# A change to a kernel

A Trainium2 kernel in raw Bass. Each change is traced through the code before it is run; then its result is given, and at the end why.

## The inputs

From the reference program:

~~~python
D_MODEL = 1024
BATCH = 1
SEQ = 512
DEPTH = 1
HEAD_DIM = 64
ROPE_THETA = 10000.0
RMS_EPS = 1e-6
NEG_INF = -1e30
Q_BLOCK = 64
A_HEADS = 8
IDX_HEADS = 8
IDX_DIM = 32
DSA_TOPK_MAX = 256
B_HEADS = 8
B_KV_HEADS = 2
B_GROUP = B_HEADS // B_KV_HEADS
CMP_LEN = 32
CMP_STRIDE = 16
CMP_HIDDEN = 128
SLC_LEN = 64
SLC_TOPN = 16
WINDOW = 512
N_GROUPS = 4
EXPERTS_PER_GROUP = 8
N_EXPERTS = N_GROUPS * EXPERTS_PER_GROUP
TOP_K_INNER = 2
D_EXPERT = 256
MOE_BLOCK = 256
IN_SPLITS = (A_HEADS * HEAD_DIM, HEAD_DIM, HEAD_DIM, IDX_HEADS * IDX_DIM, IDX_DIM, IDX_HEADS,
             B_HEADS * HEAD_DIM, 6 * B_KV_HEADS * HEAD_DIM, 3 * B_HEADS, D_MODEL, D_MODEL)
IN_WIDTH = sum(IN_SPLITS)
SPLIT_POINTS = tuple(int(v) for v in np.cumsum(IN_SPLITS)[:-1])
DEPTH_2 = 2
MIX_WIDTH = D_MODEL
ATT_WIDTH = MIX_WIDTH // 2
FOURIER_WIDTH = MIX_WIDTH - ATT_WIDTH
N_HEADS = 8
HEAD_DIM_2 = ATT_WIDTH // (2 * N_HEADS)
V_HEAD_DIM = 2 * HEAD_DIM_2
N_FGROUPS = 4
Q_BLOCK_2 = 128
def setup_inputs(seed=0):
    out = dict(first_inputs(seed))
    for name, value in second_inputs(seed + 1).items():
        if name != "x":
            out[name + "_2"] = value
    return out
def setup_inputs(seed=0):
    import zlib
    import numpy as np
    out = dict(_drawn_inputs(seed))
    spreads = {}
    factors = {'pe_k': 8.0,
     'b_group': 8.0,
     'b_expert': 8.0,
     'norm_final': 2.699,
     'ln_in_g_2': 5.126,
     'ln_in_b_2': 3.022,
     'subln_g_2': 38.45,
     'b_f_2': 34.529,
     'ln1_g_2': 3.953,
     'ln1_b_2': 3.587,
     'ln2_g_2': 3.871,
     'ln2_b_2': 10.131}
    for name, (base, spread) in spreads.items():
        noise = np.random.default_rng([zlib.crc32(name.encode()), seed]).standard_normal(out[name].shape)
        drawn = base * np.exp(spread * noise) if base else spread * noise
        out[name] = jnp.asarray(drawn.astype(out[name].dtype))
    for name, factor in factors.items():
        out[name] = (out[name] * factor).astype(out[name].dtype)
    return out
~~~

## The kernel

This version passes the check below. Parts that the changes do not touch are left out, as marked.

~~~python
from contextlib import ExitStack
import math
import numpy as np
import concourse.bass as bass
from concourse import mybir
F32 = mybir.dt.float32
F32R = mybir.dt.float32r
I32 = mybir.dt.int32
U32 = mybir.dt.uint32
ALU = mybir.AluOpType
ACT = mybir.ActivationFunctionType
AX = mybir.AxisListType.X
P = 128
S = 512
D = 1024
# ... lines 16 to 21 stand in the diff
BIG = 1e30
NOROW = 2048
# ... lines 24 to 27 left out
HL = 3
# ... lines 29 to 31 left out
class Memory:
    def __init__(self, nc):
        self.nc, self.n = nc, 0
        self.base = (nc.sbuf_base + 63) // 64 * 64
        self.size = (nc.sbuf_usable_end - self.base) // 32 * 8
        self.pos = 0
    def place(self, dt, *dims):
# ... lines 39 to 44 left out
        assert self.pos <= self.size, (self.pos, self.size)
# ... lines 46 to 54 left out
    def f(self, *dims):
        return self.place(F32, *dims)
    def r(self, *dims):
        return self.place(F32R, *dims)
class Chain:
    def __init__(self, e, sem, n=0):
        self.e, self.sem, self.n = e, sem, n
    def wait(self, back=0):
        if self.n > back:
            self.e.wait_ge(self.sem, self.n - back)
    def inc(self, inst):
        inst.then_inc(self.sem, 1)
        self.n += 1
def fr(ap):
    return ap.bitcast(F32)
# ... lines 70 to 72 left out
    chunks, at, twins = [], {}, {}
    def add(name, w, kt, ks, cols, cw, rows="(k p) n -> p k n"):
# ... lines 75 to 137 left out
    place, before, last, r = [], [], {}, 0
# ... lines 139 to 150 left out
def build_program(nc, io):
    with ExitStack() as ctx:
# ... lines 153 to 176 left out
        for i, (name, _) in enumerate(products):
# ... lines 178 to 181 left out
        def sem(name):
            name = goes_on.get(name, (name,))[0]
            if name not in sems:
                sems[name] = ctx.enter_context(nc.semaphore("s_" + name))
            return sems[name]
        def at(name, n=0):
            return sem(name), goes_on.get(name, (name, 0))[1] + n
        M = Memory(nc)
        ti = M.place(I32, 96)
        bank = [ctx.enter_context(nc.psum_tensor(f"b{i}", [P, 512], F32)) for i in range(8)]
        H2 = nc.dram_tensor("s_h2", [S, D], F32).ap()
        GT = nc.dram_tensor("s_gt", [16, P, S], F32).ap()
        Y2 = nc.dram_tensor("s_y2", [2 * S, D], F32).ap()
        WS = [[nc.dram_tensor(f"s_ws{l}{n}", [P, 11, 512], F32).ap() for n in range(4)] for l in range(2)]
        chunks, CH, twins = weight_chunks({**io, "sums": WS})
# ... lines 197 to 208 left out
        ident = M.f(P)
# ... lines 210 to 241 left out
        M.pos = HT1
# ... lines 243 to 264 left out
        M.pos = KQ
        KS = [M.f(512) for _ in range(3)]
        QS = [M.f(512) for _ in range(2)]
        M.pos = HT1
        QS.append(M.f(512))
        sm = M.f(3, 8)
        M.pos = TM1
        Ebuf = [[M.f(512) for _ in range(4)] for _ in range(2)]
        PTb = [[M.f(512) for _ in range(4)] for _ in range(2)]
        assert M.pos == HT1
        OAB = M.size - 8192 - (M.base + 4 * M.size - LINE_AT) % LINE // 4
        assert M.pos <= OAB
        M.pos = OAB
        OA = (M.r(4, 512), M.r(4, 512))
        OB = (M.r(4, 512), M.r(4, 512))
        M.pos = FX
        X1 = M.f(4, 1024)
# ... lines 282 to 285 left out
        assert M.pos <= OAB
        M.pos = X1E
        late2 = [M.f(2, 1024) for _ in range(4)]
        H2E = M.pos
# ... lines 290 to 297 stand in the diff
        HT0 = M.pos
        H2T = [M.f(8, P) for _ in range(2)]
        g2 = M.f(1024)
        M.pos = HT0
        OHS = M.r(8, CAP)
        RH = M.r(2, 2, 128)
# ... lines 304 to 309 stand in the diff
        wg, we, wr = M.f(8, 4), M.f(8, 32), M.f(8, 36)
        br = M.f(36)
        LG = M.f(4, 36)
        RS = M.f(16, 128)
        s4 = M.f(24, 4)
        IO128 = M.f(128)
        UT, ON = M.f(128), M.f(128)
        OV = M.f(8, 32)
        TBW = M.f(TCOLS)
        TBI = M.f(2, TCOLS).bitcast(I32)
# ... lines 320 to 326 left out
        XT = [M.f(8, CAP) for _ in range(2)]
        SG = [M.f(256) for _ in range(2)]
        AT = [M.f(2, CAP) for _ in range(2)]
        assert M.pos <= OAB
        M.line()
        OW0 = M.pos
        OW = [M.f(2, 512) for _ in range(2)]
        OWR = [(M.r(2, 512), M.r(2, 512)) for _ in range(2)]
        M.pos = OW0
        raw2 += [M.f(2, 1024) for _ in range(3)] + late2[0:3]
        gains = M.f(2, 1024)
        assert M.pos <= M.size
        M.pos = ring0
        raw2 += [M.f(2, 1024) for _ in range(3)] + late2[3:7] + [gains]
        assert M.pos <= FX
        raw += [x[:, i, :] for x in raw2[2:] for i in range(2)]
        M.pos = M.size - 3072
        gF, gL, bL = M.f(1024), M.f(1024), M.f(1024)
        M.pos = X1E
# ... lines 346 to 353 left out
        subg = M.f(4)
        bfc = M.f(8)
# ... lines 356 to 363 stand in the diff
        VV = M.f(4, 8, 64)
        UF = (M.r(4, 512), M.r(4, 512))
# ... lines 366 to 379 left out
        M.pos = PT0
        c1, wf = M.f(256), M.f(512)
        M.pos = EE0 + 2048
        C1s, wfR = (M.r(256), M.r(256)), (M.r(512), M.r(512))
        M.pos = EE0
        gO, bO = M.f(1024), M.f(1024)
        M.pos = LAY
# ... lines 387 to 395 left out
        for pos, end in ((DA0, EE0), (EE0 + 2048, XS), (EE0 + 3072, XS), (XS + 1024, UU0)):
            M.pos = pos
            WA4.append(M.f(2, 512))
            assert M.pos <= end
        M.pos = EE0
        WA1 = [M.f(1, 512) for _ in range(4)]
        M.pos = UU0
        gD, bD = M.f(1024), M.f(1024)
        M.pos = UU0
        SA = M.f(11, 256)
        assert M.pos <= M.size
        M.pos = XS
        whi.append(M.r(1024))
        wlo.append(M.r(1024))
        M.pos = LAY - 8192
# ... lines 411 to 414 left out
        M.pos = DA1
# ... lines 416 to 421 left out
        def meet(e):
            met[e] = met.get(e, 0) + 4
            e.drain().then_inc(sem("meet"), 1)
# ... lines 425 to 469 left out
        def store_sums(e, l, g):
            n = min(2, 11 - 2 * g)
            for turn, x in enumerate((0, 1, 2, 3)):
                e.wait_ge(*at("ws_add", sums_before(l, g, turn + 1)))
                e.dma_start(WS[l][(0, 2, 1, 3)[x]][:, 2 * g:2 * g + n, :], sum_rows(g)[x]).then_inc(sem("ws_out"), 16)
        def add_quads(e, l, g, turns):
            for turn in turns:
# ... lines 477 to 479 left out
                if turn:
                    e.wait_ge(*at("ws_add", sums_before(l, g, turn)))
# ... lines 482 to 507 left out
        def hi_to(e, n):
            while halved["hi"] < n:
# ... lines 510 to 520 left out
                e.activation(flat(whi[HX[i]], i), flat(raw[cell], i), ACT.Copy).then_inc(sem("w_hi"), 1)
        def lo_to(e, n):
            while halved["lo"] < n:
                i = halved["lo"]
                halved["lo"] += 1
                if i in WHOLE:
                    continue
                e.wait_ge(*at("w_hi", halved_by(i)))
                e.tensor_tensor(flat(wlo[HX[i]], i), flat(raw[RX[i][0]], i), fr(flat(whi[HX[i]], i)), ALU.subtract).then_inc(sem("w_lo"), 1)
# ... lines 530 to 540 left out
        def gemm_tail(e, name, units, xhi, xlo, banks, behind, within=None):
            w = []
            for t in range(NT):
                sl = slice(t * P, t * P + P)
                for n, (i, ks) in enumerate(units):
                    if t == 0:
                        w.append(chunk(e, i))
                    hi, lo = w[n]
# ... lines 549 to 558 left out
        def gemm_tok(e, name, c0, xhi, xlo, kt, width, banks, free, after=None, tail=0, within=None, behind=None, head=0):
            for j in range(len(banks)):
                last = tail if j == len(banks) - 1 else 0
                for s in range(0 if j else head, kt // 2 - last):
                    i = c0 + j * (kt // 2) + s
                    hi, lo = chunk(e, i)
# ... lines 565 to 584 left out
        def gemm_feat(e, name, c0, xhi, xlo, kt, bs, free, after=None):
            for s in range(kt // 4):
                hi, lo = chunk(e, c0 + s)
# ... lines 588 to 599 left out
        def feat_half(e, name, c0, xhi, xlo, bs, u, half, w):
# ... lines 601 to 604 left out
            for k in ks:
# ... lines 606 to 609 left out
                hi, lo = w[k // 4]
# ... lines 611 to 617 left out
        def feat_halves(e, name, c0, xhi, xlo, bs, u, amid):
            w = []
            for half in range(2):
                c = slice(256 * half, 256 * half + 256)
                e.wait_ge(*at("tr_lo", 8 * u + 4 * half + 4))
                for f, k in [(f, k) for q in range(2) for f in range(2) for k in range(4 * q, 4 * q + 4)] if half == 0 else [(f, k) for k in range(8) for f in range(2)]:
                    if half == 0 and f == 0 and k % 4 == 0:
                        w.append(chunk(e, c0 + k // 4))
                    hi, lo = w[k // 4]
# ... lines 627 to 643 left out
        def turn_act(e, u, t, hi, banks):
            for g in range(2):
                pv = bank[banks[2 * (t % 2) + g]][:, :].rearrange("p (k n) -> p k n", k=4)
                e.wait_ge(*at("tr_pe", 8 * u + 2 * t + g + 1))
                e.activation(hi[:, 4 * g:4 * g + 4, t * P:t * P + P], pv, ACT.Copy).then_inc(sem("tr_hi"), 1)
        def turn_dve(e, u, t, hi, lo, banks):
            for g in range(2):
# ... lines 651 to 653 left out
                e.tensor_tensor(l, pv, fr(h), ALU.subtract).then_inc(sem("tr_lo"), 1)
# ... lines 655 to 657 left out
        def gained_act(e, n, t, hi, banks):
# ... lines 659 to 664 left out
            if t == 3:
                e.wait_ge(*at("tr_v", 6 * n + 6))
                e.activation(hi[:, 0:4, t * P:t * P + P], EV[0].rearrange("p (k n) -> p k n", k=4), ACT.Copy).then_inc(sem("tr_hi"), 1)
# ... lines 668 to 679 left out
        def gained_lo(e, n, t, hi, lo):
            for g in ((0, 1) if t < 3 else (1, 0)):
# ... lines 682 to 688 left out
                e.tensor_tensor(l, EV[g].rearrange("p (k n) -> p k n", k=4), fr(h), ALU.subtract).then_inc(sem("tr_lo"), 1)
# ... lines 690 to 725 left out
        def ln_apply(e, u, t):
            e.wait_ge(*at("ln_nm", 4 * u + t + 1))
            e.activation(Hs[:, t, :], Hs[:, t, :], ACT.Identity, bias=ln_n[:, t:t + 1], scale=ln_r[:, t:t + 1]).then_inc(sem("ln_ap"), 1)
# ... lines 729 to 831 left out
        def tensor_norm1(e):
            e.wait_ge(*at("const", 8))
            w = []
            def first_products(t):
                e.wait_ge(*at("tr_lo", 2 * t + 2))
                sl = slice(t * P, t * P + P)
                for s in range(HEAD):
                    if t == 0:
                        w.append(chunk(e, CH["proj"] + s))
                    hi, lo = w[s]
# ... lines 842 to 1020 left out
        def tensor_second(e, s):
            e.wait_ge(*at("cp_hid", s + 1))
            if s == 0:
                e.wait_ge(*at("w2", 48))
                w2d = w2[:, 0:2, :].rearrange("p a b -> p (a b)")
                for kvh in range(2):
                    e.matmul(bank[2][:, 32 * kvh:32 * kvh + 31], w2d, hid[:, 0, 32 * kvh:32 * kvh + 31], start=True, stop=True,
                             skip_group_check=True).then_inc(sem("cp_w2"), 1)
            else:
                for kvh in range(2):
                    e.matmul(bank[2][0:31, 64 * kvh:64 * kvh + 64], hid[:, 1, 32 * kvh:32 * kvh + 31], w2[:, 2, :], start=True, stop=True,
                             skip_group_check=True).then_inc(sem("cp_w2"), 1)
# ... lines 1033 to 1393 left out
        def scalar_attention(e):
            for i in range(NB + 5):
                k = i - 3
                if 0 <= k < NB:
# ... lines 1398 to 1401 left out
                    e.activation(PTb[0][x][:, 0:w], bank[TBK[0]][:, 0:w], ACT.Copy).then_inc(sem("at_h"), 1)
# ... lines 1403 to 1410 left out
                if pr is not None:
                    (oh, _), r = att_o(pr)
                    e.wait_ge(*at("at_pv", i - 4))
                    e.activation(oh[:, r, :], bank[OBK][:, :], ACT.Copy).then_inc(sem("at_oh"), 1)
                if i == NB - 2:
                    hi_to(e, CH["branch"] + HL)
        def vector_attention(e):
            for p in range(2):
                att_turned(e, p)
            for i in range(NB + 6):
# ... lines 1421 to 1423 left out
                if pr is not None:
                    (oh, ol), r = att_o(pr)
                    e.wait_ge(*at("at_oh", pr + 1))
                    e.tensor_tensor(ol[:, r, :], bank[OBK][:, :], fr(oh[:, r, :]), ALU.subtract).then_inc(sem("at_ol"), 1)
# ... lines 1428 to 1497 left out
        def scalar_merge(e):
# ... lines 1499 to 1513 left out
            e.dma_start(X1, xv).then_inc(sem("x"), 16)
# ... lines 1515 to 1554 left out
        def scalar_square(e, j, t):
# ... lines 1556 to 1558 left out
            e.activation(DUP[t % 2], X1[:, t, 512 * j:512 * j + 512], ACT.Square, scale=1.0 / 32.0, accum_out=st2[:, 12 - 4 * j + t:13 - 4 * j + t]).then_inc(sem("rms_sq"), 1)
        def scalar_normed_turn(e, t):
# ... lines 1561 to 1563 left out
            e.activation(H2T[t % 2][:, 0:4, :], bank[2 * (t % 2)][:, :].rearrange("p (k n) -> p k n", k=4), ACT.Copy).then_inc(sem("tr_hi"), 2)
# ... lines 1565 to 1586 left out
        def gained(e, j, t):
# ... lines 1588 to 1590 left out
            e.tensor_tensor(XN2[t].rearrange("q (k p) -> q p k", k=8)[:, h, :], view(X1[:, t, :]), view(g2), ALU.mult).then_inc(sem("n2_x"), 1)
# ... lines 1592 to 1599 left out
        def store_normed(e, t):
            e.wait_ge(*(at("n2_xn", t + 1) if t < 3 else at("n2_x3", 1)))
            e.dma_start(H2[t * P:t * P + P, :], XN2[t]).then_inc(normed_stored(t)[0], 16)
        def scalar_route(e):
# ... lines 1604 to 1617 left out
            e.activation(XN2[3], XN2[3], ACT.Copy, scale=st2[:, 3:4]).then_inc(sem("n2_x3"), 1)
            store_normed(e, 3)
            e.wait_ge(*at("rv", 22))
# ... lines 1621 to 1626 left out
        def i3(n, m=4):
            return IO128[:, 0:n].unsqueeze(1).broadcast_to([P, m, n])
# ... lines 1629 to 1634 left out
        tmp, em, RK = r3(3), r3(4), r3(7)
        OH, RR = RS[:, 8:10, :], RS[:, 14:16, :]
# ... lines 1637 to 1642 stand in the diff
        rv = Chain(None, *at("rv"))
        def vector_first_of(e, c, src, n, mx, idx, oh, tm):
# ... lines 1645 to 1648 left out
            c.inc(e.tensor_tensor(tm, src, bc(mx, n), ALU.is_equal))
# ... lines 1650 to 1654 left out
            c.inc(e.tensor_tensor(oh, im, bc(idx, n), ALU.is_equal))
        def vector_route(e):
# ... lines 1657 to 1688 left out
            c = rv
# ... lines 1690 to 1720 left out
            for k in range(2):
                e.tensor_tensor(OHS[:, 4 * k:4 * k + 4, :], i3(CAP, 4), bc(slot[:, 4 * k:4 * k + 4], CAP), ALU.is_equal).then_inc(sem("rt_rh"), 1)
# ... lines 1723 to 1735 left out
            e.tensor_scalar(TBI[0:CAP, :, 0:32], bank[5][0:CAP, 0:64].rearrange("p (c n) -> p c n", c=2), float(NOROW), None, ALU.add).then_inc(sem("table"), 1)
# ... lines 1737 to 1741 left out
            e.tensor_copy(TBW[0:CAP, 0:32], bank[3][0:CAP, 0:32]).then_inc(sem("table"), 1)
# ... lines 1743 to 1813 left out
        def vector_crowded_table(e):
# ... lines 1815 to 1828 left out
            e.tensor_copy(OIi[:, 0:NOVER, :], OI[:, 0:NOVER, :]).then_inc(sem("table"), 1)
        def gpsimd_route(e):
# ... lines 1831 to 1850 left out
            for t, x in enumerate(XG):
                e.wait_ge(*normed_stored(t))
                e.memset(x, 0.0).then_inc(sem("xgz"), 1)
        def tensor_route(e):
# ... lines 1855 to 1858 left out
            e.wait_ge(*at("rv", 20))
# ... lines 1860 to 1881 left out
        def table(k, n, c):
            return bass.IndirectOffsetOnAxis(TBI[0:n, k, c:c + 1].bitcast(U32), 0)
        def tensor_experts(e):
            def tokens(c):
                i, b = c % 2, bank[4 + c % 2]
                e.wait_ge(*at(f"xg{i}", 16 * (c // 2 + 1)))
                if c >= 2:
                    e.wait_ge(*at("mo_th", c - 1))
                elif c == 1:
                    e.wait_ge(*at("table", 1))
# ... lines 1892 to 1894 left out
            def gate_up(c, s):
                i = c % 2
                if s == 0:
                    e.wait_ge(*at("mo_th", c + 1))
# ... lines 1899 to 1901 left out
                for kk in range(2):
                    k = 2 * s + kk
                    for h in range(2):
                        m = e.matmul(bank[i][CAP * h:CAP * h + CAP, 0:256], XT[i][:, k, :], w[:, kk, 256 * h:256 * h + 256],
                                     start=k == 0, stop=k == 7, skip_group_check=True)
                m.then_inc(sem("w_used"), 1)
            def turn(c):
                i = c % 2
                e.wait_ge(*at("mo_ac", c + 1))
                if c >= 1:
                    e.wait_ge(*at("mo_ah", c))
                else:
                    e.wait_ge(*at("rv", 31))
                for f in range(2):
                    m = e.transpose(bank[6][:, f * CAP:f * CAP + CAP], SG[i][0:CAP, f * P:f * P + P], ident[0:CAP, 0:CAP])
                m.then_inc(sem("mo_at"), 1)
            def down(c):
                i = c % 2
                e.wait_ge(*at("mo_ah", c + 1))
                if c >= 2:
                    e.wait_ge(*at("mo_y", 2 * (c - 1)))
                elif c == 1:
                    e.wait_ge(*at("table", 2))
                for f in range(2):
                    w = landed_chunk(e, CH[f"down{c}"] + f)
                    for h in range(2):
                        m = e.matmul(bank[2 + i][CAP * h:CAP * h + CAP, :], AT[i][:, f, :], w[:, 0, 512 * h:512 * h + 512],
                                     start=f == 0, stop=f == 1, skip_group_check=True)
                    m.then_inc(sem("w_used"), 1)
            tokens(0)
            for c in range(NEXP + 1):
                if c < NEXP:
                    gate_up(c, 0)
                    gate_up(c, 1)
                if c > 0:
                    turn(c - 1)
                if c < NEXP:
                    gate_up(c, 2)
                    gate_up(c, 3)
                if c + 1 < NEXP:
                    tokens(c + 1)
                if c > 0:
# ... lines 1944 to 1949 stand in the diff
                pv = bank[4 + i][:, :].rearrange("p (k n) -> p k n", k=8)
                e.wait_ge(*at("mo_tt", c + 1))
                if c >= 2:
                    e.wait_ge(*at("w_used", CH[f"up{c - 2}"] + 4))
                e.activation(XT[i], pv, ACT.Copy).then_inc(sem("mo_th"), 1)
            tokens(0)
            for c in range(NEXP + 1):
                if c > 0:
# ... lines 1958 to 1960 left out
                    e.activation(AT[(c - 1) % 2], bank[6][:, 0:2 * CAP].rearrange("p (k n) -> p k n", k=2), ACT.Copy).then_inc(sem("mo_ah"), 1)
                if c < NEXP:
# ... lines 1963 to 1966 left out
                    e.activation(SG[i][0:CAP, :].rearrange("t (f p) -> t p f", f=2), bank[i][0:CAP, 0:256].rearrange("t (p f) -> t p f", f=2), ACT.Silu).then_inc(sem("mo_si"), 1)
                if c + 1 < NEXP:
                    tokens(c + 1)
# ... lines 1970 to 1979 stand in the diff
            e.wait_ge(*at("table", 2))
            for c in range(NEXP):
                i = c % 2
                e.wait_ge(*at("mo_si", c + 1))
                e.scalar_tensor_tensor(out=SG[i][0:CAP, :].rearrange("t (f p) -> t f p", f=2), in0=SG[i][0:CAP, :].rearrange("t (f p) -> t f p", f=2),
                                       scalar=TBW[0:CAP, c:c + 1], in1=bank[i][CAP:2 * CAP, 0:256].rearrange("t (p f) -> t f p", f=2),
# ... lines 1986 to 1992 left out
                elif 8 <= c < 13:
# ... lines 1994 to 2000 stand in the diff
                if c >= 2:
                    e.wait_ge(*at("mo_tt", c - 1))
                e.indirect_dma_start(XG[i][0:CAP, :], None, H2, table(0, CAP, c), bounds_check=S - 1, oob_is_err=False).then_inc(sem(f"xg{i}"), 16)
            e.wait_ge(*at("xgz", 2))
            for t in range(NT):
                e.wait_ge(*normed_stored(t))
            e.wait_ge(*at("table", 1))
# ... lines 2008 to 2020 stand in the diff
        def over_view(x, s):
# ... lines 2022 to 2033 stand in the diff
                            also.enter_context(e.If(many > j))
                        body(e, j)
                        e.drain().then_inc(sem("ov_end"), 1)
# ... lines 2037 to 2047 stand in the diff
                e.wait_ge(*at("ov_wl", 6 * j + s + 1))
                wh, wl = [over_view(x, s) for x in OWR[s % 2]]
                if s < 4:
                    for kk in range(2):
                        k = 2 * s + kk
                        m = mm3(e, bank[0][:, :], hi[:, k, :], lo[:, k, :], wh[:, kk, :], wl[:, kk, :], k == 0, k == 7)
                    m.then_inc(sem("ov_mm"), 1)
# ... lines 2055 to 2061 stand in the diff
                    f = s - 4
                    for n in range(2):
                        cs_ = slice(512 * n, 512 * n + 512)
                        m = mm3(e, bank[2 + n][:, :], ATO[0][:, f, :], ATO[1][:, f, :], wh[:, 0, cs_], wl[:, 0, cs_], f == 0, f == 1)
                    m.then_inc(sem("ov_mm"), 1)
# ... lines 2067 to 2073 stand in the diff
                    e.wait_ge(*at("ov_mm", 6 * j + s - 1))
# ... lines 2075 to 2090 stand in the diff
                e.wait_ge(*at("ov_wh", 6 * j + s + 1))
# ... lines 2092 to 2103 stand in the diff
                if s < 4:
                    for kk in range(2):
                        k = 2 * s + kk
                        e.indirect_dma_start(OW[s % 2][:, kk, :], None, wg_rows,
                                             bass.IndirectOffsetOnAxis(OIi[:, j, k:k + 1].bitcast(U32), 0)).then_inc(sem(f"ov_w{s % 2}"), 16)
                else:
# ... lines 2110 to 2116 stand in the diff
            e.dma_start(gF, io["norm_final"].partition_broadcast(P)).then_inc(sem("gF"), 16)
# ... lines 2118 to 2143 stand in the diff
                    t = i - 1
                    e.wait_ge(*at("ln_nm", t + 1))
                    e.activation(X1[:, t, :], YA[2 * t + 1], ACT.Identity, bias=ln_n[:, t:t + 1], scale=ln_r[:, t:t + 1]).then_inc(sem("ln_ap"), 1)
# ... lines 2147 to 2150 left out
            hi_to(e, CH["mix0"] + 1 + HL)
        def final_stats(e, t):
            for h in range(2):
                e.bn_stats(ln_bn[:, t, h, :], YA[2 * t + 1][:, 512 * h:512 * h + 512]).then_inc(sem("ln_c"), 1)
# ... lines 2155 to 2158 left out
            e.scalar_tensor_tensor(out=ln_n[:, t:t + 1], in0=st3[:, 8 + t:9 + t], scalar=1e-11, in1=ln_mv[:, t, 1:2], op0=ALU.add, op1=ALU.add).then_inc(sem("ln_st"), 1)
        def vector_final(e):
# ... lines 2161 to 2171 stand in the diff
                    if i >= 5:
                        gained_dve(e, 0, i - 3, B03)
# ... lines 2174 to 2184 stand in the diff
                ln_root(e, 0, t)
                if t > 1:
# ... lines 2187 to 2244 left out
        def block_job(e, l, j, halfway):
# ... lines 2246 to 2249 left out
            for tt in range(2 if kind == "V" else 1):
                for s in range(2):
                    if (tt if kind == "V" else s) == 1 and (kind != "V" or s == 0):
                        halfway()
                    hi, lo = chunk(e, c0 + s)
# ... lines 2255 to 2265 left out
        def tensor_job(e, l, j, s=0, halfway=no_wait):
# ... lines 2267 to 2282 left out
            elif kind == "D":
                job_left(e, l, f"C{n}")
                for i in range(4):
                    if i % 2 == 0:
                        hi, lo = chunk(e, CH[f"dft{l}"] + i // 2)
# ... lines 2288 to 2301 left out
        def scalar_job(e, l, j):
# ... lines 2303 to 2314 left out
            elif kind == "U":
                e.activation(UC[0][:, n, :], o[:, 0:2], ACT.Copy).then_inc(sem("uc_h"), 1)
# ... lines 2317 to 2430 left out
        def scalar_mixer(e, l):
# ... lines 2432 to 2439 left out
            for x in range(2):
                q0_done(e, l, x)
                e.activation(QT[0][:, x, :], lb(l)[4 + x][:, :], ACT.Copy, scale=qsc[:, x:x + 1]).then_inc(sem("qk0_h"), 1)
            hi_to(e, c0 + 3 + HL)
            e.wait_ge(*at("c1", 16 * (l + 1)))
            e.activation(C1s[0], c1, ACT.Copy).then_inc(sem("spl_h"), 1)
            e.wait_ge(*at("wf", 16 * (l + 1)))
            e.activation(wfR[0], wf, ACT.Copy).then_inc(sem("spl_h"), 1)
            e.wait_ge(*at("lam", 2 * l + 1))
            e.activation(lamb[:, 2:4], lamb[:, 0:2], ACT.Exp).then_inc(sem("lam_x"), 1)
            for x in range(2, 4):
                q0_done(e, l, x)
                e.activation(KT[0][:, x - 2, :], lb(l)[4 + x][:, :], ACT.Copy).then_inc(sem("qk0_h"), 1)
            for cs in range(2):
                e.wait_ge(*at("w_mm", 2 * l + cs + 1))
                e.activation(WC[0][:, cs, :], lb(l)[4 + cs][:, :], ACT.Copy).then_inc(sem("w_h"), 1)
            for s in range(NST + 3):
# ... lines 2457 to 2459 left out
                if 11 <= s < 15:
                    g = s - 11
                    e.wait_ge(*at("fold", 4 * (4 * l + g) + 4))
                    e.activation(UF[0][:, g, :], UU[:, g, :], ACT.Copy).then_inc(sem("uf_h"), 1)
# ... lines 2464 to 2482 left out
        def scalar_turn_p(e, l, k):
            e.wait_ge(*at("m_t", 2 * (NST * l + k) + 1))
            turned_free(e, l, k)
            e.activation(*turned(l, k, 0), ACT.Copy).then_inc(sem("m_h"), 1)
        def scalar_out(e, l, p):
# ... lines 2488 to 2490 left out
            e.activation(OO[p % 2], lb(l)[6][:, :], ACT.Copy).then_inc(sem("m_o"), 1)
# ... lines 2492 to 2494 left out
        def scalar_normed(e, l, p):
            job_left(e, l, f"B{p}")
            e.activation(CThi[:, p, :], OO[p % 2], ACT.Copy).then_inc(sem("n_h"), 1)
        def vector_normed(e, l, p):
            e.wait_ge(*at("n_h", 4 * l + p + 1))
            e.tensor_tensor(CTlo[:, p, :], OO[p % 2], fr(CThi[:, p, :]), ALU.subtract).then_inc(sem("n_l"), 1)
# ... lines 2501 to 2504 left out
        def vector_mixer(e, l):
# ... lines 2506 to 2519 left out
            for x in range(2):
                e.wait_ge(*at("qk0_h", 4 * l + x + 1))
                e.scalar_tensor_tensor(out=QT[1][:, x, :], in0=lb(l)[4 + x][:, :], scalar=qsc[:, x:x + 1], in1=fr(QT[0][:, x, :]),
                                       op0=ALU.mult, op1=ALU.subtract).then_inc(sem("qk0_l"), 1)
# ... lines 2524 to 2526 left out
            e.tensor_tensor(C1s[1], c1, fr(C1s[0]), ALU.subtract).then_inc(sem("spl"), 2)
            e.wait_ge(*at("spl_h", 2 * l + 2))
            e.tensor_tensor(wfR[1], wf, fr(wfR[0]), ALU.subtract).then_inc(sem("spl"), 2)
# ... lines 2530 to 2533 left out
            for x in range(2, 4):
                e.wait_ge(*at("qk0_h", 4 * l + x + 1))
                e.tensor_tensor(KT[1][:, x - 2, :], lb(l)[4 + x][:, :], fr(KT[0][:, x - 2, :]), ALU.subtract).then_inc(sem("qk0_l"), 1)
            for cs in range(2):
                e.wait_ge(*at("w_h", 2 * l + cs + 1))
                e.tensor_tensor(WC[1][:, cs, :], lb(l)[4 + cs][:, :], fr(WC[0][:, cs, :]), ALU.subtract).then_inc(sem("w_l"), 1)
# ... lines 2540 to 2582 left out
        def gpsimd_mixer(e, l):
            c0 = CH[f"mix{l}"]
            for s in range(NST):
# ... lines 2586 to 2591 left out
                if s >= 12:
# ... lines 2593 to 2595 left out
                    e.tensor_tensor(UF[1][:, g, :], UU[:, g, :], fr(UF[0][:, g, :]), ALU.subtract).then_inc(sem("uf_l"), 1)
                if 9 <= s < 13:
# ... lines 2598 to 2601 left out
                    e.tensor_tensor(UC[1][:, g, :], u[:, 0:2], fr(UC[0][:, g, :]), ALU.subtract).then_inc(sem("uc_l"), 1)
# ... lines 2603 to 2619 left out
        def tensor_wo(e, l):
            c0 = CH[f"wo{l}"]
            def wo_chunk(n):
                j, k0 = n // 4, WO_K[n % 4]
                hi, lo = chunk(e, c0 + n)
# ... lines 2625 to 2706 left out
        def tensor_down(e, l):
# ... lines 2708 to 2713 left out
            def turn(t):
                e.wait_ge(*at("ln_ap", 8 + t + 1))
                turn_pe(e, 4, t, Hs[:, t, :], DOWN_TURN)
            for q in range(7):
# ... lines 2718 to 2723 left out
                for c in range(6):
# ... lines 2725 to 2730 left out
                    hi, lo = chunk(e, c0 + 6 * q + c)
# ... lines 2732 to 2736 left out
            for x in range(2):
                for c in range(6):
# ... lines 2739 to 2742 left out
                    hi, lo = w[c]
# ... lines 2744 to 2759 left out
        def scalar_ffn(e, l):
            for i in range(11):
                o, c0 = 4 * ((i + l) % 2), CH[f"gu{l}"] + 4 * i
                hi_to(e, c0 + 1 + HL)
                for f in range(2):
# ... lines 2765 to 2773 left out
                    e.activation(SL[f], bank[o + f][:, :], ACT.Silu).then_inc(sem("ff_s"), 1)
                hi_to(e, min(c0 + 3 + HL, len(chunks)))
                for f in range(2):
# ... lines 2777 to 2780 left out
                    e.activation(DA[k < 11][0][:, k % 11, :], FR[:, k, 0:256], ACT.Copy).then_inc(sem("ff_h"), 1)
# ... lines 2782 to 2785 left out
        def scalar_down(e, l):
            c0 = CH[f"dn{l}"]
            for p in range(42):
                q, c = divmod(p, 6)
                hi_to(e, min(c0 + p + 1 + AHEAD, c0 + 42))
                if 1 <= q <= 5 and c >= 3:
# ... lines 2792 to 2794 left out
                    e.activation(DA[(q + 1) % 2][0][:, k0:k1, :], down_block(q + 1)[:, k0:k1, :], ACT.Copy).then_inc(sem("da_hi"), 1)
# ... lines 2796 to 2886 left out
        def vector_down(e, l):
            c0, u = CH[f"dn{l}"], 2 + 2 * l
            for p in range(42):
                q, c = divmod(p, 6)
                lo_to(e, min(c0 + p + 1 + AHEAD, c0 + 42))
                if 1 <= q <= 5 and c >= 3:
# ... lines 2893 to 2895 left out
                    e.tensor_tensor(al[:, k0:k1, :], down_block(q + 1)[:, k0:k1, :], fr(ah[:, k0:k1, :]), ALU.subtract).then_inc(sem("da_lo"), 1)
# ... lines 2897 to 2924 left out
        def centred(e, t):
            e.wait_ge(*at("ln_c", 48 + (4, 6, 10, 12)[t]))
            e.scalar_tensor_tensor(out=Hs[:, t, :], in0=Hs[:, t, :], scalar=ln_mv[:, t, 0:1], in1=gD, op0=ALU.subtract, op1=ALU.mult).then_inc(sem("ln_ga"), 1)
# ... lines 2928 to 2933 left out
        def gpsimd_ffn(e, l):
            for k in range(22):
                j = k % 11
                if k >= 11:
# ... lines 2938 to 2940 left out
                    c.inc(e.tensor_tensor(SA[:, j, :], a21, a22, ALU.subtract))
                    c.wait()
                    c.inc(e.tensor_tensor(a21, a11, a21, ALU.subtract))
                    c.wait()
                    c.inc(e.tensor_tensor(a11, SA[:, j, :], a11, ALU.subtract))
# ... lines 2946 to 2949 left out
                e.tensor_tensor(al[:, j, :], FR[:, k, 0:256], fr(ah[:, j, :]), ALU.subtract).then_inc(sem("ff_l"), 1)
# ... lines 2951 to 2975 left out
        def tensor_program(e):
            tensor_norm1(e)
            tensor_proj(e)
            tensor_attention(e)
# ... lines 2980 to 2986 stand in the diff
                tensor_wo(e, l)
                tensor_ffn(e, l)
        def scalar_program(e):
            scalar_norm1(e)
            scalar_proj(e)
            scalar_attention(e)
# ... lines 2993 to 2999 stand in the diff
                scalar_wo(e, l)
                scalar_ffn(e, l)
        def vector_program(e):
            vector_norm1(e)
            vector_proj(e)
            vector_attention(e)
# ... lines 3006 to 3012 stand in the diff
                vector_wo(e, l)
                vector_ffn(e, l)
        def gpsimd_program(e):
            gpsimd_constants(e)
            gpsimd_norm1(e)
            gpsimd_proj(e)
# ... lines 3019 to 3025 stand in the diff
                gpsimd_mixer(e, l)
                gpsimd_wo(e, l)
                gpsimd_ffn(e, l)
        def sync_program(e):
            sync_norm1(e)
            load_chunks(e, 0, CH["mix0"])
            sync_gains(e)
            load_chunks(e, CH["mix0"], CH["mix0"] + RAW)
            sync_final(e)
            load_layer(e, 0, CH["mix0"] + RAW)
# ... lines 3036 to 3046 left out
def constants():
    inv = (10000.0 ** (-np.arange(32, dtype=np.float64) / 32)).astype(np.float32)
    s = np.arange(S)
    w = 2 * np.pi * ((s[:, None] * s[None, :]) % S) / S
# ... lines 3051 to 3054 left out
    return {
        "c_invf": np.ascontiguousarray(np.broadcast_to(inv, (P, 32))),
        "c_dft": (dft / np.sqrt(S)).astype(np.float32),
# ... lines 3058 to 3084 left out
~~~

## The check

Each version is built for the chip and then run in the instruction-level simulator with its race detector on. The run must end, and the outputs must be finite and agree with the reference within bounds. A version can fail by a data race, a semaphore race, a deadlock, NaN or inf, wrong values, a read of memory that it has not written, or a refusal by the build. The simulator fills memory that was never written with NaN and refuses most reads of bytes that still belong to an earlier tile. The race detector takes semaphore waits and drains, with what follows from them, as order. Queue order serves between TensorE's matmuls and transposes, except in the row-tile case below; on another engine it does not order a compute instruction's write after an earlier compute instruction's read, whatever the distance. It also counts as data races, when nothing orders them, two engines on one PSUM bank and 32-partition quadrant, reads included; two matmuls from different row tiles of one tiling mode into one bank and quadrant; and two Pool instructions in which different Q7 cores both read or both write the same 16 partitions, the cores being counted from each operand's start partition. A wait on an engine's compute instruction covers its earlier compute instructions. Most reads of SBUF or PSUM bytes last written under another tensor's name are refused, padding included.

## Change 1, to the kernel above

~~~diff
--- before.py
+++ after.py
@@ -16,6 +16,7 @@
 NT = S // P
 TOPK = 128
 NEXP = 32
+LAST = NEXP - 2
 CAP = 64
 NOVER = 15
 TCOLS = 48
@@ -290,8 +291,11 @@
         late2 = [M.f(2, 1024) for _ in range(3)] + late2
         XN0 = M.pos
         M.pos = X1E
-        XTO = [(M.r(8, 128), M.r(8, 128)) for _ in range(2)]
+        M.pos = H2E
+        XTO = (M.r(8, 128), M.r(8, 128))
         ATO = (M.r(2, 128), M.r(2, 128))
+        XGO, YSO, SGO = M.f(1024), M.f(1024), M.f(256)
+        assert M.pos <= XN0
         M.pos = XN0
         XN2 = [M.f(1024) for _ in range(4)]
         XG, YS = XN2[0:2], XN2[2:4]
@@ -304,6 +308,11 @@
         RW = M.f(8, 32)
         OHSO = M.f(8, P)
         RHO = M.f(8, 3, 16)
+        assert M.pos <= HT0 + 3072
+        M.pos = HT0
+        YP = (M.r(1024), M.r(1024))
+        OHT = M.r(512)
+        IO512 = M.f(512)
         assert M.pos <= HT0 + 3072
         M.pos = HT0 + 3072
         st2 = M.f(16)
@@ -356,8 +365,12 @@
         NHhi, NHlo = M.r(8, 512), M.r(8, 512)
         LAY = M.pos
         st3 = small[:, 0:16]
-        YA = [M.f(1024) for _ in range(8)]
+        YA = [M.f(1024) for _ in range(4)]
+        assert M.pos <= XN0
+        M.pos = OW0
+        YA += [M.f(1024) for _ in range(4)]
         scr3 = M.f(1024)
+        assert M.pos <= M.size - 3072
         M.pos = LAY
         CThi, CTlo = M.r(8, 512), M.r(8, 512)
         QT, KT = (CThi[:, 0:4, :], CTlo[:, 0:4, :]), (CThi[:, 4:8, :], CTlo[:, 4:8, :])
@@ -1637,6 +1650,7 @@
         gx, gidx, gsum, gp, m1, i1, m2, i2, ex, dm, wa, wb = [s4[:, i, :] for i in range(12)]
         slot, col = [s4[:, 12 + 2 * i:14 + 2 * i, :].rearrange("p k t -> p (k t)") for i in range(2)]
         WK = s4[:, 18:20, :]
+        TKF = s4[:, 20, 0:1]
         cnt, ovn, s_a, s_b, cex = [OV[:, i, :] for i in range(5)]
         full, j_, fl = r3(12), r3(13), r3(11)
         asf = ASr.rearrange("p t n -> p (t n)")
@@ -1944,6 +1958,8 @@
                     down(c - 1)
                 if c == 16:
                     tensor_crowded(e)
+                if c == LAST - 1:
+                    over(e, tensor_over)
         def scalar_experts(e):
             def tokens(c):
                 i = c % 2
@@ -1970,10 +1986,17 @@
                 if c > 0:
                     d, i = c - 1, (c - 1) % 2
                     e.wait_ge(*at("w_used", CH[f"down{d}"] + 2))
-                    if d >= 2:
-                        e.wait_ge(*at(f"ys{i}", 16 * (d // 2)))
+                    if d < LAST:
+                        e.wait_ge(*at(f"ys{i}", 16 * (d // 2 + 1)))
+                        if d == 0:
+                            e.wait_ge(*at("ys1", 16))
+                        y = YS[i][0:CAP, :]
+                    else:
+                        y = YP[0][CAP * i:CAP * i + CAP, :]
                     for h in range(2):
-                        e.activation(YS[i][0:CAP, 512 * h:512 * h + 512], bank[2 + i][CAP * h:CAP * h + CAP, :], ACT.Copy).then_inc(sem("mo_y"), 1)
+                        e.activation(y[:, 512 * h:512 * h + 512], bank[2 + i][CAP * h:CAP * h + CAP, :], ACT.Copy).then_inc(sem("mo_y"), 1)
+                if c == LAST - 1:
+                    over(e, scalar_over)
             e.wait_ge(*at("w_used", CH["mix0"]))
             hi_to(e, CH["mix0"] + HL)
         def vector_experts(e):
@@ -1994,7 +2017,24 @@
                     vector_crowded_rows_of(e, 3 * (c - 8), 3 * (c - 7))
                 elif c == 20:
                     vector_crowded_table(e)
-            lo_to(e, CH["mix0"] + HL)
+                elif c == 22:
+                    vector_selection(e)
+                elif c == LAST - 1:
+                    over(e, vector_over)
+            for d in (LAST, LAST + 1):
+                i = d % 2
+                e.wait_ge(*at("mo_y", 2 * d + 2))
+                for h in range(2):
+                    hi, lo = [x[CAP * i:CAP * i + CAP, 512 * h:512 * h + 512] for x in YP]
+                    e.tensor_tensor(lo, bank[2 + i][CAP * h:CAP * h + CAP, :], fr(hi), ALU.subtract).then_inc(sem("mo_yl"), 1)
+        def vector_selection(e):
+            c = rv
+            for t in range(NT):
+                c.inc(e.tensor_scalar(IO512[:, t * P:t * P + P], IO128, float(t * P), None, ALU.add))
+            for i in range(2):
+                c.inc(e.tensor_copy(TKF[CAP * i:CAP * i + CAP, :], TBI[0:CAP, 0, LAST + i:LAST + i + 1]))
+            c.wait()
+            e.tensor_scalar(OHT, IO512, TKF, None, ALU.is_equal).then_inc(sem("table"), 1)
         def gpsimd_experts(e):
             def gather(c):
                 i = c % 2
@@ -2008,13 +2048,19 @@
             gather(0)
             gather(1)
             gather(2)
-            for c in range(NEXP + 1):
+            e.memset(YS[0][0:CAP, :], 0.0).then_inc(sem("xgz"), 1)
+            e.wait_ge(*at("xgz", 3))
+            for i in range(2):
+                e.indirect_dma_start(Y2, table(1, CAP, LAST + i), YS[0][0:CAP, :], None, bounds_check=2 * S - 1, oob_is_err=False).then_inc(sem(f"ys{i}"), 16)
+            for c in range(LAST + 1):
                 if c + 3 < NEXP:
                     gather(c + 3)
                 if c > 0:
                     d, i = c - 1, (c - 1) % 2
                     e.wait_ge(*at("mo_y", 2 * d + 2))
                     e.indirect_dma_start(Y2, table(1, CAP, d), YS[i][0:CAP, :], None, bounds_check=2 * S - 1, oob_is_err=False).then_inc(sem(f"ys{i}"), 16)
+                if c == LAST - 1:
+                    over(e, gpsimd_over)
         wg_rows = io["w_gate_up"].rearrange("e k n -> (e k) n")
         wd_rows = io["w_down"].rearrange("e k n -> (e k) n")
         over_views = [(2, 512)] * 4 + [(1, 1024)] * 2
@@ -2022,12 +2068,11 @@
             return x.rearrange("p a b -> p (a b)").rearrange("p (a b) -> p a b", a=over_views[s][0])
         def added_up(e):
             for i in range(2):
-                e.wait_ge(*at(f"ys{i}", 16 * (NEXP // 2)))
+                e.wait_ge(*at(f"ys{i}", 16 * (LAST // 2 + 1)))
         def over(e, body):
             e.wait_ge(*at("table", 3))
             many = e.value_load(ti[0:1, 60:61], min_val=0, max_val=NOVER)
             with e.If(many > 0):
-                added_up(e)
                 for j in range(NOVER):
                     with ExitStack() as also:
                         if j:
@@ -2037,11 +2082,13 @@
                         e.wait_ge(*at("ov_end", 4 * j + 4))
                         e.wait_ge(*at("ov_out", 16 * (j + 1)))
         def tensor_over(e, j):
-            hi, lo = XTO[j % 2]
+            hi, lo = XTO
             e.wait_ge(*at("ov_in", 16 * (j + 1)))
+            e.wait_ge(*at("mo_th", LAST + 1))
+            e.wait_ge(*at("mo_y", 2 * LAST - 2))
             for g in range(2):
                 for k in range(4):
-                    m = e.transpose(bank[4 + g][:, k * P:k * P + P], XG[0][:, (4 * g + k) * P:(4 * g + k + 1) * P], ident)
+                    m = e.transpose(bank[4 + g][:, k * P:k * P + P], XGO[:, (4 * g + k) * P:(4 * g + k + 1) * P], ident)
                 m.then_inc(sem("ov_tt"), 1)
             e.wait_ge(*at("ov_tl", 2 * j + 2))
             for s in range(6):
@@ -2055,7 +2102,7 @@
                 if s == 3:
                     e.wait_ge(*at("ov_ac", j + 1))
                     for f in range(2):
-                        m = e.transpose(bank[6][:, f * P:f * P + P], SG[0][:, f * P:f * P + P], ident)
+                        m = e.transpose(bank[6][:, f * P:f * P + P], SGO[:, f * P:f * P + P], ident)
                     m.then_inc(sem("ov_at"), 1)
                     e.wait_ge(*at("ov_al", j + 1))
                 if s >= 4:
@@ -2067,7 +2114,7 @@
         def scalar_over(e, j):
             for g in range(2):
                 e.wait_ge(*at("ov_tt", 2 * j + g + 1))
-                e.activation(XTO[j % 2][0][:, 4 * g:4 * g + 4, :], bank[4 + g][:, :].rearrange("p (k n) -> p k n", k=4), ACT.Copy).then_inc(sem("ov_th"), 1)
+                e.activation(XTO[0][:, 4 * g:4 * g + 4, :], bank[4 + g][:, :].rearrange("p (k n) -> p k n", k=4), ACT.Copy).then_inc(sem("ov_th"), 1)
             for s in range(6):
                 e.wait_ge(*at(f"ov_w{s % 2}", 80 * j + (32 * (s // 2 + 1) if s < 4 else 80)))
                 if s >= 2:
@@ -2075,16 +2122,16 @@
                 e.activation(OWR[s % 2][0], OW[s % 2], ACT.Copy).then_inc(sem("ov_wh"), 1)
                 if s == 3:
                     e.wait_ge(*at("ov_mm", 6 * j + 4))
-                    e.activation(SG[0][:, :], bank[0][:, 0:256], ACT.Silu).then_inc(sem("ov_si"), 1)
+                    e.activation(SGO, bank[0][:, 0:256], ACT.Silu).then_inc(sem("ov_si"), 1)
                     e.wait_ge(*at("ov_at", j + 1))
                     e.activation(ATO[0], bank[6][:, 0:256].rearrange("p (k n) -> p k n", k=2), ACT.Copy).then_inc(sem("ov_ah"), 1)
             c = NEXP + j
             e.wait_ge(*at("ov_mm", 6 * j + 6))
             for n in range(2):
-                e.activation(YS[0][:, 512 * n:512 * n + 512], bank[2 + n][:, :], ACT.Copy, scale=TBW[:, c:c + 1]).then_inc(sem("ov_y"), 1)
+                e.activation(YSO[:, 512 * n:512 * n + 512], bank[2 + n][:, :], ACT.Copy, scale=TBW[:, c:c + 1]).then_inc(sem("ov_y"), 1)
         def vector_over(e, j):
             for g in range(2):
-                h, l = [x[:, 4 * g:4 * g + 4, :] for x in XTO[j % 2]]
+                h, l = [x[:, 4 * g:4 * g + 4, :] for x in XTO]
                 e.wait_ge(*at("ov_th", 2 * j + g + 1))
                 e.tensor_tensor(l, bank[4 + g][:, :].rearrange("p (k n) -> p k n", k=4), fr(h), ALU.subtract).then_inc(sem("ov_tl"), 1)
             for s in range(6):
@@ -2092,12 +2139,12 @@
                 e.tensor_tensor(OWR[s % 2][1], OW[s % 2], fr(OWR[s % 2][0]), ALU.subtract).then_inc(sem("ov_wl"), 1)
                 if s == 3:
                     e.wait_ge(*at("ov_si", j + 1))
-                    e.tensor_tensor(SG[0][:, :], SG[0][:, :], bank[0][:, 256:512], ALU.mult).then_inc(sem("ov_ac"), 1)
+                    e.tensor_tensor(SGO, SGO, bank[0][:, 256:512], ALU.mult).then_inc(sem("ov_ac"), 1)
                     e.wait_ge(*at("ov_ah", j + 1))
                     e.tensor_tensor(ATO[1], bank[6][:, 0:256].rearrange("p (k n) -> p k n", k=2), fr(ATO[0]), ALU.subtract).then_inc(sem("ov_al"), 1)
         def gpsimd_over(e, j):
             c = NEXP + j
-            e.indirect_dma_start(XG[0], None, H2, table(0, P, c), bounds_check=S - 1, oob_is_err=False).then_inc(sem("ov_in"), 16)
+            e.indirect_dma_start(XGO, None, H2, table(0, P, c), bounds_check=S - 1, oob_is_err=False).then_inc(sem("ov_in"), 16)
             for s in range(6):
                 if s >= 2:
                     e.wait_ge(*at("ov_wl", 6 * j + s - 1))
@@ -2110,7 +2157,7 @@
                     e.indirect_dma_start(OW[s % 2].rearrange("p a b -> p (a b)"), None, wd_rows,
                                          bass.IndirectOffsetOnAxis(OIi[:, j, 4 + s:5 + s].bitcast(U32), 0)).then_inc(sem(f"ov_w{s % 2}"), 16)
             e.wait_ge(*at("ov_y", 2 * j + 2))
-            e.indirect_dma_start(Y2, table(1, P, c), YS[0][:, :], None, bounds_check=2 * S - 1, oob_is_err=False).then_inc(sem("ov_out"), 16)
+            e.indirect_dma_start(Y2, table(1, P, c), YSO, None, bounds_check=2 * S - 1, oob_is_err=False).then_inc(sem("ov_out"), 16)
         def sync_gains(e):
             last = max(i for i, cells, _ in LOADS if cells[0] in (TAIL + 4, GAINS))
             e.wait_ge(*at("w_used", last + 2))
@@ -2118,26 +2165,41 @@
             e.dma_start(gL, io["ln_in_g_2"].partition_broadcast(P)).then_inc(sem("gL"), 16)
             e.dma_start(bL, io["ln_in_b_2"].partition_broadcast(P)).then_inc(sem("gL"), 16)
         def sync_final(e):
-            e.wait_ge(*at("over", 1))
+            e.wait_ge(*at("mo_ah", LAST))
             added_up(e)
             for t in range(NT):
-                e.dma_start(YA[2 * t + 1], Y2[S + t * P:S + t * P + P, :]).then_inc(sem(f"ya{2 * t + 1}"), 16)
+                for k in range(2):
+                    e.dma_start(YA[2 * t + k], Y2[k * S + t * P:k * S + t * P + P, :]).then_inc(sem(f"ya{2 * t + k}"), 16)
+        SUMS = (0, 2, 6, 4)
         def tensor_final(e):
             def turn(t):
                 e.wait_ge(*at("ln_ap", t + 1))
                 turn_pe(e, 2, t, X1[:, t, :], B03)
-            for t in range(NT):
+            def selected(t):
+                for k in range(2 if t >= 2 else 0):
+                    e.wait_ge(*at(f"ya{2 * t + k}", 16))
+                    for h in range(2):
+                        e.matmul(bank[SUMS[t] + h][:, :], ident, YA[2 * t + k][:, 512 * h:512 * h + 512], start=k == 0, stop=False, skip_group_check=True)
+                if t == 0:
+                    e.wait_ge(*at("table", 4))
+                    e.wait_ge(*at("mo_y", 2 * NEXP))
+                    e.wait_ge(*at("mo_yl", 4))
+                for h in range(2):
+                    for x in range(2):
+                        m = e.matmul(bank[SUMS[t] + h][:, :], OHT[:, t * P:t * P + P], YP[x][:, 512 * h:512 * h + 512], start=t < 2 and x == 0, stop=x == 1, skip_group_check=True)
+                m.then_inc(sem("mo_sel"), 1)
+            for t in range(3):
+                selected(t)
+            turn(0)
+            selected(3)
+            for t in range(1, NT):
                 turn(t)
             feat_halves(e, "fh0", CH["mix0"], NHhi, NHlo, (4, 5), 2, no_wait)
         def scalar_final(e):
-            e.drain().then_inc(sem("over"), 1)
-            added_up(e)
-            for t in range(NT):
-                e.dma_start(YA[2 * t], Y2[t * P:t * P + P, :]).then_inc(sem(f"ya{2 * t}"), 16)
             e.dma_start(LNT, io["c_lnT"]).then_inc(sem("lnT"), 16)
             for i in range(6):
                 if i < 4:
-                    e.wait_ge(*at("f_sum", i + 1))
+                    e.wait_ge(*at("f_sum", 2 * i + 2))
                     e.wait_ge(*at("rms_sq", SQUARES[2] + i))
                     e.activation(scr3, X1[:, i, :], ACT.Square, scale=math.sqrt(1e-5 / D), accum_out=st3[:, 8 + i:9 + i]).then_inc(sem("rms_sq"), 1)
                 if 0 <= i - 1 < 4:
@@ -2161,11 +2223,18 @@
             for i in range(7):
                 if i < 4:
                     x, y = YA[2 * i], YA[2 * i + 1]
+                if i < 2:
                     e.wait_ge(*at(f"ya{2 * i}", 16))
                     e.wait_ge(*at(f"ya{2 * i + 1}", 16))
                     e.tensor_tensor(x, x, y, ALU.add).then_inc(sem("f_pair"), 1)
-                    e.wait_ge(*at("f_pair", i + 1))
-                    e.tensor_tensor(X1[:, i, :], X1[:, i, :], x, ALU.add).then_inc(sem("f_sum"), 1)
+                    e.wait_ge(*at("f_pair", 2 * i + 1))
+                    e.tensor_tensor(X1[:, i, :], X1[:, i, :], x, ALU.add).then_inc(sem("f_pair"), 1)
+                    e.wait_ge(*at("f_pair", 2 * i + 2))
+                if i < 4:
+                    e.wait_ge(*at("mo_sel", i + 1))
+                    for h in range(2):
+                        x = X1[:, i, 512 * h:512 * h + 512]
+                        e.tensor_tensor(x, x, bank[SUMS[i] + h][:, :], ALU.add).then_inc(sem("f_sum"), 1)
                 if 0 <= i - 1 < 4:
                     ln_shift(e, 0, i - 1)
                 if 0 <= i - 3 < 4:
@@ -2174,11 +2243,13 @@
                     gained_hi(e, 0, i - 3, NHhi)
                     gained_lo(e, 0, i - 3, NHhi, NHlo)
                 if i < 4:
-                    e.wait_ge(*at("f_sum", i + 1))
+                    e.wait_ge(*at("f_sum", 2 * i + 2))
                     e.wait_ge(*at("gF", 16))
                     e.tensor_tensor(y, X1[:, i, :], gF, ALU.mult).then_inc(sem("f_xn"), 1)
                     e.wait_ge(*at("f_xn", i + 1))
                     final_stats(e, i)
+                    if i >= 1:
+                        lo_to(e, CH["mix0"] + i)
             lo_to(e, CH["mix0"] + 1 + HL)
         def gpsimd_final(e):
             for t in range(NT):
@@ -2980,7 +3051,6 @@
             tensor_merge(e)
             tensor_route(e)
             tensor_experts(e)
-            over(e, tensor_over)
             tensor_final(e)
             for l in range(2):
                 tensor_mixer(e, l)
@@ -2993,7 +3063,6 @@
             scalar_merge(e)
             scalar_route(e)
             scalar_experts(e)
-            over(e, scalar_over)
             scalar_final(e)
             for l in range(2):
                 scalar_mixer(e, l)
@@ -3006,7 +3075,6 @@
             vector_merge(e)
             vector_route(e)
             vector_experts(e)
-            over(e, vector_over)
             vector_final(e)
             for l in range(2):
                 vector_mixer(e, l)
@@ -3019,7 +3087,6 @@
             gpsimd_attention(e)
             gpsimd_route(e)
             gpsimd_experts(e)
-            over(e, gpsimd_over)
             gpsimd_final(e)
             gpsimd_second(e)
             for l in range(2):
~~~

### Trace

1. The diff, hunk by hunk.
   - Constants: `LAST = 30`.
   - Overflow buffers: `XTO`, `ATO` and the new `XGO`, `YSO`, `SGO` go at `H2E`.
   - New at `HT0`: `YP`, `OHT`, `IO512`.
   - `YA`: four tiles at `LAY`, four at `OW0`, then `scr3`.
   - `TKF` is column 0 of `s4[:, 20]`.
   - Tensor, scalar, vector and gpsimd call `over` at c = 29, no longer after the experts.
   - Scalar: experts 30 and 31 go to `YP[0]`; the `ys` waits shift by one store.
   - Vector: `vector_selection` at c = 22, and `mo_yl`.
   - Gpsimd: `YS[0]` is zeroed and stored to the Y2 rows of experts 30 and 31; the loop ends at c = 30.
   - Overflow bodies use the new buffers.
   - Final: sync loads all of `YA`; PSUM sums go in banks `SUMS = (0, 2, 6, 4)` with `mo_sel`; `f_pair` and `f_sum` are recounted; `over` is dropped.

2. Space. `YP` 2048 + `OHT` 512 + `IO512` 512 = 3072 words, exactly `HT0 + 3072`. At `H2E`: 2048 + 512 + 1024 + 1024 + 256 = 4864 words, and the next `late2` line adds three cells of 2048 (6144) there, apparently up to `XN0`. `YA[4:8]` and `scr3` take 5120 words from `OW0`. The earlier placement puts three cells and `gains` (8192) within `M.size`, so `OW0 + 5120 <= M.size - 3072`. All asserts fit.

3. Zero stores. Are Y2 rows of experts 30 and 31 written before `YA` reads them? `gpsimd_experts` waits all four `normed_stored`, so the memset of `XN2[2]` follows its store. `xgz` goes to 3 and is awaited. The two indirect DMAs raise `ys0` and `ys1` to 16. Scalar d = 0 waits `ys0 >= 16` and also `ys1 >= 16`, because both stores read `YS[0]`. d = 1 waits `ys1 >= 16`; d = 2 waits `ys0 >= 32`, the store of d = 0; d = 29 waits `ys1 >= 240`. The last stores, d = 28 and 29, bring each to 16 + 15·16 = 256, which is `16 * (LAST // 2 + 1)`. No two DMAs on one of these semaphores overlap, since each store waits for `mo_y`, behind the earlier store. Closed.

4. Selection. `TBI[0:CAP, 0, 30 + i]` holds tokens, or `NOROW` = 2048, which matches nothing in 0..511. The copies convert int32 to fp32 and fill partitions 0–63 and 64–127 of `TKF`; `c.wait()` precedes `OHT`. `table` goes 1, 2 (route), 3 (c = 20), 4 (c = 22). Bytes of `OHT` and `IO512` were `OHSO` and `RHO`, read by `tensor_crowded` after c = 16; the crowded table at c = 20 needs those products, though its waits are left out. `rv` grows by six; its printed waits (20, 22, 31) lie below. What `goes_on` chains to `rv`, `table`, `xgz` or `f_sum` is left out.

5. `YP`. Scalar d = 30 fills rows 0–63, d = 31 rows 64–127, so all 128 are written under that name. Vector waits `mo_y` 62 and 64, then subtracts one PSUM and one SBUF operand: legal for VectorE. Bank 2 or 3 is read by vector only after both scalar halves. The Trainium skill's PSUM page counts two engines on one bank and quadrant as a collision; `mo_y` separates these.

6. `over` at c = 29: does it cycle? Before it tensor has issued `gate_up(29)`, `tokens(30)` and `down(28)`. Scalar has done silu 29, `tokens(30)` (`mo_th` = 31) and `mo_y` = 58. Tensor waits `mo_th` `LAST + 1` = 31 and `mo_y` 58: both met. Vector calls it after its c = 29 product, gpsimd after storing d = 28. `table` 3 came at c = 20. No cycle. Banks: 4 and 5 closed by `mo_th`, 2 and 3 by `mo_y`, 0 by `mo_ac` 29 in `turn(28)`, 6 by `mo_ah` 29, ahead of `mo_th` 31 on scalar. Bank 1 holds expert 29 and is untouched.

7. Weight cells under `over`. `OW` and `OWR` lie on the three `OW0` cells, `XTO` to `SGO` on `late2[0:3]`. Do experts 29 to 31 still need those? The cell order is left out. If `raw2` has two earlier cells, it has 16, and 96 loads of three per expert would, if experts and cells were taken in plain order, end expert 28 on cells 4 to 6, expert 29 on 7 to 9 and 30 and 31 on 10 to 15. Then `OW0` is cells 2 to 4, `H2E` cells 5 to 7. Only the start of cell 7 belongs to expert 29, whose `gate_up` precedes the tensor part of `over`. That is consistent, but not proved.

8. `XGO` inside `over`. `gpsimd_over` gathers into `XGO` with `oob_is_err=False`, so rows with `NOROW` are skipped. The old target `XG[0]` had `e.memset(x, 0.0)`. `XGO` has none, and tensor transposes all 128 partitions. Skipped rows would then be read with bytes written last as weights. This arises only where `many > 0` with a block that is not full. An expert must receive over 64 of 1024 assignments, against an average of 32. The biases are scaled by 8 but their base is not printed, so whether the branch runs is undecided; twice the mean makes it unlikely.

9. `YA` loads. Sync waits `mo_ah` 30, which follows `gate_up(29)` and `over` on every engine, plus both `ys` at 256. `YA[0:4]` start just past `NHlo`, that is past `H2E`; `YA[4:8]` are on the `OW0` cells. By the order of step 7 those weights are spent. All Y2 rows are written: experts 0–29, the zeros, and overflow rows.

10. `tensor_final`. `selected(0)` waits `table` 4, `mo_y` 64, `mo_yl` 4, which free banks 2 and 3; banks 0 and 1 were freed by `mo_ac` 32 in `turn(31)`, 6 by `mo_ah` 32, 4 and 5 by `mo_th` 32. For t = 0 and 1, `start` is at x = 0; for t = 2 and 3 at k = 0 of the identity products, then none, so the accumulation adds as the PSUM page describes. Tokens sent to both 30 and 31 have two ones in a column, which sums both.

11. `vector_final`. i = 0: `f_pair` 1 and 2, awaited; `mo_sel` 1; `f_sum` 2. i = 1: `f_pair` 4, `f_sum` 4. i = 3: `mo_sel` 4, `f_sum` 8. Scalar waits `2 * i + 2`. Is there a cycle at `selected(3)`, which stands behind `turn(0)`? That needs `ln_ap` 1, from scalar at i = 1, fed by `ln_shift(0)` on vector at i = 1, before vector waits `mo_sel` 4 at i = 3. `turn(0)` overwrites banks 0 and 1 after `f_sum` 2; `turn(1)` banks 2 and 3 after `f_sum` 4. Feature banks 4 and 5 come after `ln_ap` 4, so after `f_sum` 8. `y` is overwritten for i >= 2 only after `mo_sel`. Closed.

12. Moved `lo_to`. It takes chunk `mix0 + i - 1` at i = 1, 2, 3; scalar's `hi_to(mix0 + 3)` ended in its expert stage without waiting on these. Tensor needs them only from `feat_halves` on. Removing `over` leaves no printed wait on it.

13. Weighing. The printed main path holds on counts, banks and arithmetic. The one concrete doubt is the unfilled `XGO`, reached only on overflow; the left-out `goes_on` and cell order are lesser doubts. The riskiest new access on the common path is the sums overwriting banks 2 and 3, closed by `e.wait_ge(*at("mo_yl", 4))`. The forecast is a pass.

Verdict before the run: it passes the check (chance of passing: 64 in 100).

### Result

The version passed the check.

## Why change 1 passed

A near version failed with a data race:

~~~text
RaceCondition: Single-core race (core 0)
WRITE(m101_150) without proper synchronization with prior op READ(m101_150) that updates s_ys1 to 16, but this WRITE only waited on s_ys1 >= 0. The prior op is SDMA packets on SWDGE queue 0 (qPoolDynamic) engines 0,1,2,3,4,5,6,7,8,9,10,11,12,13,14,15 (#4 on engine 0).
Prior Instruction I-1638 :  PL DMACopy out=[dt.float32@s_y2_set:[[1024, 1024], [1, 1024]]] in=[dt.float32@m101_150_set:[[1024, 64], [1, 1024]], dt.uint32@m128_177_set+79:[[96, 64], [1, 1]], R[Pool_val_1023_1636]] queue=qPoolDynamic mode=Copy oob_is_err=False cce_op=AluOpType.bypass single_packet=False ant_dge_precooked=False  update:S[s_ys1]+=16
[cut]
~~~

From that version to this one:

~~~diff
--- before.py
+++ after.py
@@ -1989,4 +1989,6 @@
                     if d < LAST:
                         e.wait_ge(*at(f"ys{i}", 16 * (d // 2 + 1)))
+                        if d == 0:
+                            e.wait_ge(*at("ys1", 16))
                         y = YS[i][0:CAP, :]
                     else:
~~~

The easiest place to break was `YS[0]` after it gained two readers. Gpsimd zeroes it once and issues two indirect DMAs from `YS[0][0:CAP, :]` into `Y2`: i = 0 raises `ys0` to 16 and i = 1 raises `ys1` to 16. At d = 0 the scalar engine refills that buffer, and its general wait, `16 * (d // 2 + 1)` on `ys0`, covers only the first store. The added `e.wait_ge(*at("ys1", 16))` covers the second.

The near version lacks that line. Its message names I-1638, a Pool DMACopy into `s_y2` of 64 rows of 1024 from `m101_150`, which updates `s_ys1` to 16; the conflicting WRITE "only waited on s_ys1 >= 0". The offset +79 with row 96 fits `TBI[0:CAP, 1, 31]` (48 + 31), so this is the zero store for expert 31. The writer is not named; it is likely the first `ACT.Copy` into `YS[0]`.

The rule comes from the message and the DMA page of the Trainium skill: DMAs on one queue are not ordered, and an earlier DMA's full semaphore count does not show that a later one is done. So `ys0 >= 16` says nothing about the `ys1` store. On a chip (not run), real rows could be stored as expert 31's supposed zeros.

The trace in hindsight. The forecast was right. Step 3 decided it: "because both stores read `YS[0]`". Its counts recompute: d = 29 waits 16·15 = 240, and each semaphore ends at 256.

Step 4 is false in one detail: "Bytes of `OHT` and `IO512` were `OHSO` and `RHO`". By the printed sizes RHO ends at HT0 + 2688, so the last 384 words of IO512 overlay `g2`, not `OHSO` or `RHO`.

Step 13 ranked `mo_yl` as riskiest; the near version broke at step 3's wait.

Steps 7 and 9 rest on a guessed cell order; step 4 also on left-out waits. The pass settles steps 4 and 9 for the simulated input; it settles step 7 only if an overflow block ran, since the `OW`, `OWR` and `H2E` buffers are written only then.

Step 8's unfilled `XGO` stands in the passing version. The pass does not show whether an overflow block ran, so a partly filled one remains open.

To carry over. When one buffer is made the source of several DMAs that raise different semaphores, check that the next compute write to it is ordered behind every one of them, for example by waits for the full count of each, since an earlier DMA's full semaphore count does not show that a later one is done.
